# A change to a kernel

A Trainium2 kernel in raw Bass for eight cores. Each change is traced through the code before it is run; then its result is given, and at the end why.

## The inputs

From the reference program:

~~~python
D_MODEL = 1024
BATCH = 1
SEQ = 512
DEPTH = 2
N_A_LAYERS = DEPTH // 2
CONV_WIDTH = 3
PATTERNS = ((128, 1), (512, 4), (2048, 16))
N_GROUPS = len(PATTERNS)
H_G = 8
HEAD_DIM = 64
D_FF = 4 * D_MODEL
EPS = 1e-5
ALIBI_MAX_BIAS = 8.0
NEG_INF = -1e30
kernel_name = 'yoco_shortconv_dilated_attn_trunk'
_drawn_inputs = setup_inputs
def setup_inputs(seed: int = 0) -> dict:
    key = jax.random.key(seed)
    ks = jax.random.split(key, 14)
    n_a = N_A_LAYERS
    n_b = DEPTH - N_A_LAYERS
    qw = N_GROUPS * H_G * HEAD_DIM
    f32 = jnp.float32
    nrm = lambda k, shape: jax.random.normal(k, shape, f32)
    return {
        'x': nrm(ks[0], (BATCH, SEQ, D_MODEL)),
        'norm_mix': 1.0 + 0.05 * nrm(ks[1], (DEPTH, D_MODEL)),
        'norm_mlp': 1.0 + 0.05 * nrm(ks[2], (DEPTH, D_MODEL)),
        'w_a_in': nrm(ks[3], (n_a, D_MODEL, 3 * D_MODEL)) * D_MODEL ** -0.5,
        'conv_w': nrm(ks[4], (n_a, CONV_WIDTH, D_MODEL)) * CONV_WIDTH ** -0.5,
        'w_a_out': nrm(ks[5], (n_a, D_MODEL, D_MODEL)) * D_MODEL ** -0.5,
        'norm_kv': 1.0 + 0.05 * nrm(ks[6], (D_MODEL,)),
        'w_kv': nrm(ks[7], (D_MODEL, 2 * qw)) * D_MODEL ** -0.5,
        'w_q': nrm(ks[8], (n_b, D_MODEL, qw)) * D_MODEL ** -0.5,
        'w_o': nrm(ks[9], (n_b, H_G * HEAD_DIM, D_MODEL)) * (H_G * HEAD_DIM) ** -0.5,
        'w_up': nrm(ks[10], (DEPTH, D_MODEL, D_FF)) * D_MODEL ** -0.5,
        'w_down': nrm(ks[11], (DEPTH, D_FF, D_MODEL)) * (0.5 * D_FF ** -0.5),
        'norm_final': 1.0 + 0.05 * nrm(ks[12], (D_MODEL,)),
    }
def setup_inputs(seed=0):
    import zlib
    import numpy as np
    out = dict(_drawn_inputs(seed))
    spreads = {}
    factors = {'norm_kv': 4.213}
    for name, (base, spread) in spreads.items():
        noise = np.random.default_rng([zlib.crc32(name.encode()), seed]).standard_normal(out[name].shape)
        drawn = base * np.exp(spread * noise) if base else spread * noise
        out[name] = __import__('jax').numpy.asarray(drawn.astype(out[name].dtype))
    for name, factor in factors.items():
        out[name] = (out[name] * factor).astype(out[name].dtype)
    return out
~~~

## The kernel

This version passes the check below. Parts that the changes do not touch are left out, as marked.

~~~python
from contextlib import ExitStack
import concourse.bass as bass
from concourse import mybir
F32 = mybir.dt.float32
F32R = mybir.dt.float32r
ALU = mybir.AluOpType
ACT = mybir.ActivationFunctionType
AX = mybir.AxisListType
P = 128
SEQ = 512
D = 1024
KC = D // P
FF = 4 * D
FC = FF // P
N_GROUPS, H_G, HEAD = 3, 8, 64
# ... lines 16 to 18 left out
CLASSES = 4
# ... lines 20 to 22 left out
WINDOW, FAR, HALO = 256, 64, 2
MAIN = WINDOW + FAR
LAGGED = FAR - 1
COLS = MAIN + 2 * LAGGED + HALO
LAGS = HALO + MAIN
STRIP = WINDOW // CLASSES
PITCH = (COLS + 15) // 16 * 16
ZONE = 2 * STRIP
# ... lines 31 to 37 left out
PANEL = KC * P
RAW_RING = 12
LOOK = 4
HI_RING = LOOK + 2
HALF = PANEL // 2
IN0 = 0
OUT0 = IN0 + 3 * KC
UP0 = OUT0 + KC
DOWN0 = UP0 + FC
TILE_PANELS = KC // 2
# ... lines 48 to 56 left out
DOWN1 = UP1 + UP1_TILES * TILE_PANELS
N_PANELS = DOWN1 + FC
H_PLACES, XQ_PLACES = KC * COLS // PANEL, 2 * KC * ZONE // PANEL
# ... lines 60 to 67 left out
BANKS = 4
U_IN = 0
U_OUT = U_IN + 3 * KC
U_UP0 = U_OUT + KC
U_DOWN0 = U_UP0 + FC
U_Q = U_DOWN0 + KC
U_K = U_Q + N_GROUPS
U_V = U_K + N_K
# ... lines 76 to 84 stand in the diff
EPSC = SLOPES + H_G
SHARED = EPSC + 1
N_CONST = SHARED + HALO
STAT_WIDTHS = (COLS, MAIN)
STAT_TILES = (0, P, NEAR0, NEAR0 + P, Q0)
# ... lines 90 to 92 left out
ALL, TOP, BOTTOM = slice(0, P), slice(0, STRIP), slice(STRIP, P)
V_GROUPS = (1, 2, 0)
# ... lines 95 to 102 stand in the diff
def turn_at(t):
    pair, rest = divmod(t - FIRST_SCORES, PAIR_EVERY)
# ... lines 105 to 109 left out
        place = free.pop(0)
# ... lines 111 to 114 left out
class Steps:
    def __init__(self):
        self.n = 0
# ... lines 118 to 124 stand in the diff
        ctx.enter_context(nc.sbuf_tensor("slab", [P, (nc.sbuf_usable_end - base - 128) // 4], F32))
        end = nc.sbuf_usable_end - 64
        def place(name, shape, dt, offset):
            size = 4
            for n in shape:
                size *= n
            after = offset + (size + 31) // 32 * 32
# ... lines 132 to 137 stand in the diff
        assert after_h <= at
        xn_hi_rows, at = place("xn_hi", [KC, PITCH], F32R, at)
# ... lines 140 to 150 stand in the diff
        rstd2, at = place("rstd2", [COLS], F32, at)
        sq_sum, at = place("sq_sum", [COLS], F32, at)
        sq, at = place("sq", [COLS], F32, at)
        tmp, at = place("tmp", [2, MAIN], F32, at)
        tmp2, at = place("tmp2", [COLS], F32, at)
        cst, at = place("cst", [N_CONST], F32, at)
        ones, at = place("ones", [P], F32, at)
        idn, at = place("idn", [P], F32, at)
        ms, at = place("ms", [STAT_COLS], F32, at)
        roots, at = place("roots", [STAT_COLS], F32, at)
        ms1, at = place("ms1", [1], F32, at)
        root1, at = place("root1", [1], F32, at)
        rstd1_sq, at = place("rstd1_sq", [1], F32, at)
        ss1, at = place("ss1", [3], F32, at)
        ss_final, at = place("ss_final", [2], F32, at)
        ms_first, at = place("ms_first", [1], F32, at)
        ss_head, at = place("ss_head", [H_G], F32, at)
        rec, at = place("rec", [H_G], F32, at)
# ... lines 169 to 176 stand in the diff
        mixed, at = place("mixed", [MAIN], F32, at)
        assert at <= z_end
        xkv, at = place("xkv", [KC, 2, MAIN], F32R, x_area)
        xkv_hi, xkv_lo = (xkv[:, :, n, :] for n in range(2))
        xq_area = at
        xq_hi, at = place("xq_hi", [KC, ZONE], F32R, at)
        xq_lo, at = place("xq_lo", [KC, ZONE], F32R, at)
        xq_raw, _ = place("xq_raw", [XQ_PLACES, PANEL], F32, xq_area)
        xq_w_lo, after_xq = place("xq_w_lo", [XQ_PLACES, PANEL], F32R, xq_area)
        assert max(at, after_xq) <= x_end
        k_t, at = place("k_t", [PAIRS, SCORES], F32, z_area)
        q_tok, at = place("q_tok", [2, WIDTH], F32, at)
        q_t, at = place("q_t", [PAIRS, N_GROUPS, ZONE], F32, at)
        prob, at = place("prob", [P_RING, SCORES], F32, at)
        prob_t, at = place("prob_t", [H_G, SCORES], F32, at)
        v_sb, at = place("v_sb", [BLOCKS, WIDTH], F32, at)
        o_hi, at = place("o_hi", [PAIRS, ZONE], F32R, at)
        o_lo, at = place("o_lo", [PAIRS, ZONE], F32R, at)
        dist_area = at
        far_dist, at = place("far_dist", [SCORES], F32, at)
        h_q, at = place("h_q", [KC, ZONE], F32, at)
        strip_area = at
        third_strip, at = place("third_strip", [KC, 2, STRIP], F32R, at)
        strip_part, at = place("strip_part", [WIDTH], F32, at)
        key_part, at = place("key_part", [2, FAR_KEYS], F32, at)
        assert at <= z_end
        xn1_hi, at = place("xn1_hi", [KC, ZONE], F32R, x_area)
        xn1_lo, at = place("xn1_lo", [KC, ZONE], F32R, at)
        assert at <= xq_area
        z1_hi, at = place("z1_hi", [FC, ZONE], F32R, z_area)
        z1_lo, at = place("z1_lo", [FC, ZONE], F32R, at)
        relu1, at = place("relu1", [2, HALF], F32, at)
        zz, at = place("zz", [2, HALF], F32, at)
        h2, at = place("h2", [D], F32, at)
        h2_gained, at = place("h2_gained", [D], F32, at)
        h2_sq, at = place("h2_sq", [D], F32, at)
        final, at = place("final", [D], F32, at)
        assert at <= dist_area
        h1_t, at = place("h1_t", [D], F32, dist_area)
        assert at <= strip_area
        gfin, at = place("gfin", [D], F32, strip_area)
        assert at <= z_end
        score_banks = ctx.enter_context(nc.psum_tensor("score_banks", [P, 2 * HALF], F32))
        turn_banks = ctx.enter_context(nc.psum_tensor("turn_banks", [P, 2 * HALF], F32))
        banks = [ctx.enter_context(nc.psum_tensor(f"bank{n}", [P, HALF], F32)) for n in range(BANKS)]
# ... lines 222 to 231 stand in the diff
        hi_done, lo_done, panel_done = sem("hi_done"), sem("lo_done"), sem("panel_done")
        act_freed, dve_freed = sem("act_freed"), sem("dve_freed")
        xhi_done, xn_ready = sem("xhi_done"), sem("xn_ready")
        zhi_done, z_ready = sem("zhi_done"), sem("z_ready")
        xkvhi_done, xkv_ready, xqhi_done, xq_ready = (sem(n) for n in ("xkvhi_done", "xkv_ready", "xqhi_done",
                                                                       "xq_ready"))
        mixed_ready, h_ready = sem("mixed_ready"), sem("h_ready")
        sq_step, sq_ready = sem("sq_step"), sem("sq_ready")
        x_squared = sem("x_squared")
        ss_done, std_done, inv_ready, inv_spread = (sem(n) for n in ("ss_done", "std_done", "inv_ready", "inv_spread"))
        rstd_taken = sem("rstd_taken")
        dve_step = sem("dve_step")
# ... lines 244 to 254 left out
        zz_ready, zt_done, z1hi_done, z1_ready = sem("zz_ready"), sem("zt_done"), sem("z1hi_done"), sem("z1_ready")
        down_half = sem("down_half")
        h2_ready, h2_squared, msf_ready, stdf_done = (sem(n) for n in ("h2_ready", "h2_squared", "msf_ready",
                                                                       "stdf_done"))
        h2g_ready, invf_ready = sem("h2g_ready"), sem("invf_ready")
        out_ready, out_done = sem("out_ready"), sem("out_done")
        def freed(u):
            by_act = [(U_UP0, U_DOWN0), (U_PV - 2, U_PV), (U_UP1, U_DOWN1)]
            count = sum(max(0, min(u + 1, end) - begin) for begin, end in by_act)
            if any(begin <= u < end for begin, end in by_act):
                return act_freed, count
# ... lines 266 to 279 stand in the diff
                        for n in range(count)]
        lo_by_place = [ap[:, n, :] for ap, count in ((w_lo, RAW_RING), (h_lo, H_PLACES), (xq_w_lo, XQ_PLACES))
                       for n in range(count)]
        def panel_raw(p):
            return raw_by_place[places[p][0]]
        def panel_lo(p):
# ... lines 286 to 292 stand in the diff
            return BOTTOM if rows == TOP else TOP
        def other_tile(first):
            return STAT_TILES.index(P + Q0 - first)
# ... lines 296 to 301 left out
        def by_lag(ap):
            return ap.rearrange("p (n i) -> p n i", n=HALO)
# ... lines 304 to 307 left out
        def _(sp):
            def load(p):
                place, before, _ = places[p]
                if p == H_PLACES_FROM:
                    sp.wait_ge(hq_ready, KC)
                if p == XQ_PLACES_FROM:
# ... lines 314 to 330 stand in the diff
                load(p)
                if p == DOWN0 + RAW_RING:
                    sp.dma_start(idn[:, :], ident).then_inc(idn_ready, 16)
                if p == Q_P0 + RAW_RING:
                    sp.dma_start(far_dist[:, :], dist).then_inc(dist_ready, 16)
            sp.wait_ge(panel_done, UP1 + 1)
            sp.dma_start(gfin[:, :], gain_final).then_inc(gfin_ready, 16)
            for n, cols in enumerate(OUT_PIECES):
                sp.wait_ge(out_ready, n + 1)
                sp.dma_start(out_q[:, cols], final[:, cols]).then_inc(out_done, 16)
            sp.wait_ge(out_done, 16 * len(OUT_PIECES))
        @block.tensor
        def _(pe):
# ... lines 344 to 361 left out
            def sums_of_squares(n):
                pe.wait_ge(sq_ready, n + 1)
                if n:
                    pe.wait_ge(rstd_taken, n)
                pe.matmul(stat[:, 0:STAT_WIDTHS[n]], ones[:, :], sq_sum[:, 0:STAT_WIDTHS[n]], start=True,
                          stop=True).then_inc(ss_done, 1)
            def sorted_sums_of_squares():
                pe.wait_ge(sq_ready, 3)
                pe.wait_ge(rstd_taken, 2)
                for col, t in enumerate(STAT_TILES):
                    mm = pe.matmul(stat[:, col:col + 1], sq[:, t:t + P], ones[:, 0:1], start=col == 0,
                                   stop=col == STAT_COLS - 1, skip_group_check=True)
                mm.then_inc(ss_done, 1)
            def spread():
                pe.wait_ge(inv_ready, 1)
                for col in SPREAD_TILES:
                    t = STAT_TILES[col]
                    mm = pe.matmul(stat[:, t:t + P], roots[:, col:col + 1].broadcast_to([P, P]), idn[:, :],
                                   start=True, stop=True)
                mm.then_inc(inv_spread, 1)
            pe.wait_ge(ones_ready, 1)
# ... lines 383 to 425 stand in the diff
                              ready0=KC).then_inc(panel_done, 1)
                if n == 1:
                    sums_of_squares(1)
            for j in range(KC):
                u = U_DOWN0 + j
# ... lines 431 to 437 stand in the diff
                                  ready0=KC).then_inc(panel_done, 1)
            def turn_queries(g):
# ... lines 440 to 442 left out
                for pair in range(PAIRS):
                    cols = slice(pair * P, (pair + 1) * P)
                    mm = pe.transpose(turn_banks[:, cols], q_tok[:, g % 2, cols], idn[:, :])
                mm.then_inc(q_turned, 1)
            pe.wait_ge(idn_ready, 16)
# ... lines 448 to 454 stand in the diff
                    k = 2 * q + c
                    if g == 0:
                        pe.wait_ge(xq_ready, k + 1)
                    mm = tokens_still(p, bank(u)[:, :], xq_hi[:, k, :], xq_lo[:, k, :], halves[c], first=k == 0,
                                      last=k == KC - 1)
                mm.then_inc(panel_done, 1)
# ... lines 461 to 481 left out
            def turn_probs(n):
# ... lines 483 to 486 left out
                for b in range(BLOCKS):
                    mm = pe.transpose(turn_banks[:, b * P:(b + 1) * P], prob[:, n % P_RING, b * P:(b + 1) * P],
                                      idn[:, :])
                mm.then_inc(t_done, 1)
            def attention_steps(t):
                if turn_at(t) is not None:
                    turn_probs(turn_at(t))
                if scores_at(t) is not None:
                    scores(scores_at(t))
# ... lines 496 to 502 stand in the diff
                                  hi_ready=xkvhi_done if t == 0 else None,
                                  ready=xkv_ready if t == 0 else None).then_inc(panel_done, 1)
                else:
                    both = bank(u)[:, 0:2 * keys].rearrange("p (a b) -> p a b", a=2)
                    for k in range(KC):
# ... lines 508 to 510 left out
                        mm = pe.matmul(bank(u)[:, 0:keys], panel_lo(p)[:, w], xkv_hi[:, k, 0:keys], start=False,
                                       stop=k == KC - 1, skip_group_check=True)
                    mm.then_inc(panel_done, 1)
                if t == 1:
                    turn_queries(N_GROUPS - 1)
# ... lines 516 to 522 stand in the diff
                        pe.wait_ge(*freed(u - BANKS))
                    if (g, part) in V_STRIPS:
                        if q == 0:
                            pe.wait_ge(strip_ready, 2)
                        for c in range(2):
# ... lines 528 to 530 left out
                            mm = pe.matmul(bank(u)[:, :], both, panel_lo(p)[:, halves[c]], start=False,
                                           stop=k == KC - 1)
                        continue
                    for c in range(2):
                        k = 2 * q + c
                        mm = tokens_still(p, bank(u)[:, :], xkv_hi[:, k, tokens], xkv_lo[:, k, tokens], halves[c],
                                          first=k == 0, last=k == KC - 1)
# ... lines 538 to 545 left out
            def attend(pair):
                u = U_PV + pair
                pe.wait_ge(*freed(u - BANKS))
                if pair == 0:
                    pe.wait_ge(*freed(U_PV - 1))
                    pe.wait_ge(*freed(U_PV - 3))
                pe.wait_ge(t_used, 2 * pair + 2)
                for b in range(BLOCKS):
                    for e in range(2):
                        n = 2 * pair + e
                        mm = pe.matmul(bank(u)[e * HEAD:(e + 1) * HEAD, 0:ZONE], v_sb[:, b, n * HEAD:(n + 1) * HEAD],
                                       prob_t[:, n, b * P:(b + 1) * P], start=b == 0, stop=b == BLOCKS - 1)
                mm.then_inc(pv_done, 1)
# ... lines 559 to 565 stand in the diff
                    if last and part == 0:
                        mm.then_inc(wo_half, 1)
                mm.then_inc(panel_done, 1)
# ... lines 569 to 577 left out
            for j in range(KC):
                if j % (KC // 2) == 0:
                    pe.wait_ge(h1a_ready if j == 0 else h1b_ready, 1)
                mm = pe.transpose(turn_banks[:, j * P:(j + 1) * P], h1_t[:, j * P:(j + 1) * P], idn[:, :])
                if j % (KC // 2) == KC // 2 - 1:
                    mm.then_inc(h1_turned, 1)
            def turn_z(n):
# ... lines 585 to 589 left out
                for i in range(HALF // P):
                    c = n % 2 * HALF + i * P
                    mm = pe.transpose(turn_banks[:, c:c + P], zz[:, n % 2, i * P:(i + 1) * P], idn[:, :])
                mm.then_inc(zt_done, 1)
            for n in range(UP1_TILES):
                u = U_UP1 + n
# ... lines 596 to 602 stand in the diff
                            pe.wait_ge(xn1_ready, k + 1)
                        mm = tokens_still(p, bank(u)[:, :], xn1_hi[:, k, :], xn1_lo[:, k, :], halves[c], first=k == 0,
                                          last=k == KC - 1)
                    mm.then_inc(panel_done, 1)
                if n:
                    turn_z(n - 1)
# ... lines 609 to 615 stand in the diff
            for k in range(FC - SPLIT_END):
                down(k, 0)
                down(k, 1).then_inc(panel_done, 1)
                if k == TILE_PANELS - 1:
                    turn_z(UP1_TILES - 1)
            for k in range(FC - SPLIT_END, FC):
                mm = down(k, 0)
            mm.then_inc(down_half, 1)
            for k in range(FC - SPLIT_END, FC):
                down(k, 1).then_inc(panel_done, 1)
        @block.scalar
        def _(act):
# ... lines 628 to 634 stand in the diff
                return act.activation(out, in_, ACT.Copy, scale=cst[:, gain + j:gain + j + 1])
            def root(n, to, width):
                act.wait_ge(ss_done, n + 1)
                act.activation(to[:, 0:width], stat[:, 0:width], ACT.Sqrt, scale=1.0 / D,
# ... lines 639 to 666 stand in the diff
                    act.copy(z_hi[:, j, :], mixed[:, :]).then_inc(zhi_done, 1)
            for j in range(KC):
                act.wait_ge(*freed(U_OUT + j))
                gained(xn_hi[:, j, 0:MAIN], h[:, j, 0:MAIN], GMLP0, j).then_inc(xhi_done, 1)
                hi_part(OUT0 + j + LOOK)
            for n in range(FC):
                p, u = UP0 + n, U_UP0 + n
                act.wait_ge(panel_done, p + 1)
# ... lines 675 to 789 left out
            for part in range(2):
                cols = slice(part * HALF, (part + 1) * HALF)
                act.wait_ge(h2_ready, part + 1)
                act.activation(h2_sq[:, cols], h2[:, cols], ACT.Square,
                               accum_out=ss_final[:, part:part + 1]).then_inc(h2_squared, 1)
# ... lines 795 to 799 left out
        def _(dve):
            steps = Steps()
            def step(ins):
                ins.then_inc(dve_step, steps.add())
# ... lines 804 to 810 stand in the diff
                return dve.scalar_tensor_tensor(out=lo, in0=in_, scalar=cst[:, gain + j:gain + j + 1],
                                                in1=hi.bitcast(F32), op0=ALU.mult, op1=ALU.subtract)
            def inverse_roots(root, mean, sums, offset=EPS, apart=False):
                dve.tensor_scalar(mean, sums, 1.0 / D, offset, ALU.mult, ALU.add).then_inc(dve_step, steps.add())
# ... lines 815 to 820 left out
                ins = dve.tensor_scalar(mean, mean, -0.5, 1.5, ALU.mult, ALU.add)
# ... lines 822 to 824 left out
                return dve.tensor_tensor(root, root, mean, ALU.mult)
            def inverse_rms(n):
                cols = slice(0, STAT_WIDTHS[n])
                dve.wait_ge(std_done, n + 1)
# ... lines 829 to 890 stand in the diff
                                      cst[:, SHARED:SHARED + HALO], ALU.mult).then_inc(dve_step, steps.add())
                    step(dve.tensor_scalar(conv[:, 0, :], cu[:, HALO:HALO + MAIN], tap[0], None, ALU.mult))
                    for lag in (1, 2):
                        far = LAGS + (HALO - lag) * FAR
                        dve.scalar_tensor_tensor(out=conv[:, lag, 0:WINDOW], in0=cu[:, HALO - lag:HALO - lag + WINDOW],
                                                 scalar=tap[lag], in1=conv[:, lag - 1, 0:WINDOW], op0=ALU.mult,
                                                 op1=ALU.add).then_inc(dve_step, steps.add())
                        step(dve.scalar_tensor_tensor(out=conv[:, lag, WINDOW:], in0=cu[:, far:far + FAR],
# ... lines 899 to 906 stand in the diff
                    dve.tensor_tensor(mixed[:, :], conv[:, 2, :], gate[:, :], ALU.mult).then_inc(mixed_ready, 1)
                    dve.wait_ge(mixed_ready, j + 1)
# ... lines 909 to 916 stand in the diff
                dve.tensor_tensor(h[:, j, 0:MAIN], h[:, j, 0:MAIN], bank(u)[:, 0:MAIN],
                                  ALU.add).then_inc(dve_freed, 1)
                dve.wait_ge(*freed(u))
                dve.wait_ge(xhi_done, KC + j + 1)
                gained_lo(xn_lo[:, j, 0:MAIN], h[:, j, 0:MAIN], GMLP0, j, xn_hi[:, j, 0:MAIN]).then_inc(xn_ready, 1)
                lo_part(OUT0 + j + LOOK)
            for n in range(FC):
                p, u = UP0 + n, U_UP0 + n
                dve.wait_ge(*freed(u))
# ... lines 926 to 1101 left out
        def _(pool):
# ... lines 1103 to 1131 left out
            for n, part in enumerate((xkv_hi, xkv_lo)):
                pool.tensor_copy(third_strip[:, :, n, :], part[:, :, P:P + STRIP].bitcast(F32)).then_inc(strip_ready, 1)
# ... lines 1134 to 1136 left out
            for part in range(2):
                cols = slice(part * HALF, (part + 1) * HALF)
                pool.wait_ge(h2_ready, part + 1)
                pool.tensor_tensor(h2_gained[:, cols], h2[:, cols], gfin[:, cols], ALU.mult).then_inc(h2g_ready, 1)
# ... lines 1141 to 1147 stand in the diff
    lag_2, lag_1 = ([t - lag for t in far] for lag in (2, 1))
    shared = [0.0, 0.0]
    for n, t in enumerate((lag_2[0], lag_1[0])):
# ... lines 1151 to 1162 left out
        half = by_class[:FAR // 2]
        return P + a, [a + i for i in half] + [a + 1 + i for i in half], (2 * P, 3 * P), (a, a + 1)
    return a, [-1] * (FAR - a) + list(range(a)), (0, WINDOW), (a, a + 1)
def kernel(x, norm_mix, norm_mlp, w_a_in, conv_w, w_a_out, norm_kv, w_kv, w_q, w_o, w_up, w_down, norm_final):
# ... lines 1167 to 1171 left out
        np.asarray(a) for a in (x, norm_mix, norm_mlp, w_a_in, conv_w, w_a_out, norm_kv, w_kv, w_q, w_o,
                                w_up, w_down, norm_final))
    def blocks(w, row, col, rows=D, width=P):
        return w[row:row + rows, col:col + width].reshape(rows // P, P, width).transpose(1, 0, 2)
    panels = []
# ... lines 1177 to 1184 left out
    for pair in range(PAIRS):
        for g in range(N_GROUPS):
            panels.append(blocks(w_kv, 0, g * 2 * WIDTH + pair * P))
    for g in V_GROUPS:
        panels += [blocks(w_kv, 2 * q * P, (2 * g + 1) * WIDTH, 2 * P, HALF) for q in range(TILE_PANELS)]
    panels += [w_o[0][pair * P:(pair + 1) * P] for pair in range(PAIRS)]
# ... lines 1191 to 1199 stand in the diff
        consts[:, n * KC:(n + 1) * KC] = gain.reshape(KC, P).T
    consts[:, SLOPES:SLOPES + H_G] = [-(2.0 ** -(n + 1)) for n in range(H_G)]
    consts[:, EPSC] = EPS
    gain_final = np.ascontiguousarray(np.broadcast_to(norm_final, (P, D)))
    in_maps = []
    for core in range(N_CORES):
        start, far, _, _ = core_tokens(core)
        window = list(range(start, start + WINDOW))
# ... lines 1208 to 1217 stand in the diff
        far_keys = keys[:FAR_KEYS]
        table = []
        for g, seen_by in ((1, far_keys), (2, far_keys[P:] + far_keys[:P]),
                           (0, keys[NEAR0:NEAR0 + NEAR_KEYS])):
            key = np.array(seen_by)[None, :]
            far_by = queries - key
# ... lines 1224 to 1230 stand in the diff
    build(nc, in_maps[0])
    r = run_bass_kernel_spmd(nc, in_maps, core_ids=list(range(N_CORES)))
    out = np.zeros((1, SEQ, D), f)
    for core in range(N_CORES):
        start, _, (begin, end), classes = core_tokens(core)
        for strip, c in enumerate(classes):
            tokens = slice(begin + c, end, CLASSES)
            first = strip * STRIP + (begin + c - start - strip) // CLASSES
            out[0, tokens] = r.results[core]["out_q"][first:first + (end - begin) // CLASSES]
    return out
~~~

## The check

Each version is built for the chip and then run in the instruction-level simulator with its race detector on. The run must end, and the outputs must be finite and agree with the reference within bounds. A version can fail by a data race, a semaphore race, a deadlock, NaN or inf, wrong values, a read of memory that it has not written, or a refusal by the build. The simulator fills memory that was never written with NaN and refuses most reads of bytes that still belong to an earlier tile.

## Change 1, to the kernel above

~~~diff
--- before.py
+++ after.py
@@ -76,9 +76,10 @@
 U_PV = U_V + 2 * N_GROUPS
 U_UP1 = U_PV + PAIRS
 U_DOWN1 = U_UP1 + UP1_TILES
-EARLY, FIRST_BANKS = 4, 6
+EARLY, FIRST_BANKS = 6, 7
+PIECES = (0, 1, 3, 5, 7, KC)
 WARM_UP = 12
-AHEAD = EARLY + HI_RING
+AHEAD, LEAD, LEADS = EARLY + 3, 4, LOOK + 1
 MIX0, GMLP0, GKV, MIX1, GMLP1 = (n * KC for n in range(5))
 TAPS = 5 * KC
 SLOPES = TAPS + 3 * KC
@@ -95,8 +96,14 @@
 V_TILES = (((0, ALL, 0), (P, TOP, 1)), ((Q0, BOTTOM, 1), (0, ALL, 2)), ((NEAR0, ALL, 3), (NEAR0 + P, ALL, 4)))
 V_STRIPS = ((0, 1), (1, 0))
 P_RING = 4
+SUMS_AT = KC - 3
 SQUARES_AT, SPREAD_AT = 3, 8
 FIRST_SCORES, PAIR_EVERY, TURN_AFTER = N_GROUPS, 5, 3
+def part_after(n):
+    if n < LEAD:
+        return AHEAD + n
+    p = n + LEADS
+    return p if AHEAD + LEAD <= p < OUT0 + LOOK else None
 def scores_at(t):
     pair, rest = divmod(t - FIRST_SCORES, PAIR_EVERY)
     return pair if rest == 0 and 0 <= pair < PAIRS else None
@@ -118,7 +125,7 @@
     def add(self):
         self.n += 1
         return 1
-def yoco_core(nc, x_t, weights, consts, dist, gain_final, ident, out_q):
+def yoco_core(nc, x_t, first, weights, consts, dist, gain_final, ident, out_q):
     ctx = ExitStack()
     with ctx:
         base = (nc.sbuf_base + 63) // 64 * 64
@@ -132,6 +139,7 @@
             assert after <= end, (name, after - end)
             return nc.alloc_sbuf_tensor_at(name, [P, *shape], dtype=dt, offset=offset), after
         h, at = place("h", [KC, COLS], F32, base)
+        h_row, _ = place("h_row", [KC * COLS], F32, base)
         x_area = at
         h_raw, after_h = place("h_raw", [H_PLACES, PANEL], F32, base)
         h_lo, after_h = place("h_lo", [H_PLACES, PANEL], F32R, base)
@@ -140,11 +148,16 @@
         xn_lo_rows, x_end = place("xn_lo", [KC, PITCH], F32R, at)
         xn_hi, xn_lo = (rows[:, :, 0:COLS] for rows in (xn_hi_rows, xn_lo_rows))
         z_area = x_end
+        x_sq, at = place("x_sq", [KC, COLS], F32, z_area)
+        early_hi, early_end = place("early_hi", [KC, EARLY * P], F32R, at)
         z_hi, at = place("z_hi", [FC, MAIN], F32R, z_area)
+        assert early_end <= at
         z_lo_area = at
         z_lo, z_end = place("z_lo", [FC, MAIN], F32R, at)
         ring_area = z_end
         w_raw, _ = place("w_raw", [RAW_RING, PANEL], F32, ring_area)
+        early_raw, _ = place("early_raw", [KC * EARLY * P], F32, ring_area)
+        early_lo, _ = place("early_lo", [KC, EARLY * P], F32R, ring_area)
         w_lo, at = place("w_lo", [RAW_RING, PANEL], F32R, ring_area)
         w_hi, at = place("w_hi", [HI_RING, PANEL], F32R, at)
         rstd, at = place("rstd", [COLS], F32, at)
@@ -169,8 +182,6 @@
         mx, at = place("mx", [H_G], F32, at)
         negm, at = place("negm", [H_G], F32, at)
         scratch = z_lo_area + KC * MAIN * 4
-        x_sq, after_sq = place("x_sq", [KC, COLS], F32, z_area + KC * MAIN * 4)
-        assert after_sq <= z_lo_area
         cu, at = place("cu", [LAGS + HALO * FAR], F32, scratch)
         conv, at = place("conv", [3, MAIN], F32, at)
         gate, at = place("gate", [MAIN], F32, at)
@@ -222,10 +233,10 @@
         stat = turn_banks[:, HALF:]
         def sem(name):
             return ctx.enter_context(nc.semaphore(name))
-        half_ready = [sem(f"half_ready{n}") for n in range(EARLY)]
-        half_hi, half_lo = sem("half_hi"), sem("half_lo")
+        early_ready = [sem(f"early_ready{n}") for n in range(len(PIECES) - 1)]
+        early_hi_done, early_lo_done = sem("early_hi_done"), sem("early_lo_done")
         raw_ready = [sem(f"raw_ready{n}") for n in range(PLACES)]
-        x_ready = [sem(f"x_ready{n}") for n in range(KC)]
+        x_ready = [sem(f"x_ready{n}") for n in range(len(PIECES) - 1)]
         cst_ready, idn_ready, dist_ready, gfin_ready = (sem(n) for n in ("cst_ready", "idn_ready", "dist_ready",
                                                                          "gfin_ready"))
         ones_ready = sem("ones_ready")
@@ -266,14 +277,15 @@
             return dve_freed, u + 1 - count
         def bank(u):
             n = u % FIRST_BANKS
-            if u < U_OUT and n < 2:
-                return score_banks[:, n * HALF:(n + 1) * HALF]
+            if u < U_OUT and n in (0, 1, FIRST_BANKS - 1):
+                return (score_banks if n < 2 else turn_banks)[:, n % 2 * HALF:(n % 2 + 1) * HALF]
             return banks[(n if u < U_OUT else u) % BANKS]
         def held(u):
             if u < U_OUT:
                 return u - FIRST_BANKS
             if u < U_OUT + BANKS:
-                return max(t for t in range(U_OUT) if t % FIRST_BANKS >= 2 and t % FIRST_BANKS % BANKS == u % BANKS)
+                return max(t for t in range(U_OUT) if 2 <= t % FIRST_BANKS < FIRST_BANKS - 1
+                           and t % FIRST_BANKS % BANKS == u % BANKS)
             return u - BANKS
         places = panel_places()
         raw_by_place = [ap[:, n, :] for ap, count in ((w_raw, RAW_RING), (h_raw, H_PLACES), (xq_raw, XQ_PLACES))
@@ -286,7 +298,11 @@
             return lo_by_place[places[p][0]]
         def landed(p):
             place, _, uses = places[p]
-            return raw_ready[place], 16 * uses
+            return raw_ready[place], 16 * (uses - (place < EARLY))
+        def parts(p):
+            return p + 1 - EARLY
+        def piece(k):
+            return next(n for n, end in enumerate(PIECES[1:]) if k < end)
         def hi_slot(p):
             return p % HI_RING
         def other_half(rows):
@@ -314,17 +330,13 @@
                     sp.wait_ge(panel_done, K_P0)
                 if before is not None:
                     sp.wait_ge(panel_done, before + 1)
-                sp.dma_start(panel_raw(p), weights[p]).then_inc(raw_ready[place], 16)
-            def load_x(chunks):
-                for k in chunks:
-                    sp.dma_start(h[:, k, :], x_t[k]).then_inc(x_ready[k], 16)
-            def load_half(p, half, ready):
-                cols = slice(half * HALF, (half + 1) * HALF)
-                sp.dma_start(panel_raw(p)[:, cols], weights[p][:, cols]).then_inc(ready[p], 16)
+                sp.dma_start(panel_raw(p), weights[p - EARLY]).then_inc(raw_ready[place], 16)
             sp.dma_start(cst[:, :], consts).then_inc(cst_ready, 16)
-            for k in range(KC):
-                load_x([k])
-                load_half(k // 2, k % 2, raw_ready if k % 2 else half_ready)
+            for n, (begin, end) in enumerate(zip(PIECES, PIECES[1:])):
+                cols = slice(begin * COLS, end * COLS)
+                sp.dma_start(h_row[:, cols], x_t[:, cols]).then_inc(x_ready[n], 16)
+                cols = slice(begin * EARLY * P, end * EARLY * P)
+                sp.dma_start(early_raw[:, cols], first[:, cols]).then_inc(early_ready[n], 16)
             for p in range(EARLY, RAW_RING):
                 load(p)
             for p in range(RAW_RING, N_PANELS):
@@ -383,43 +395,41 @@
             for n in range(WARM_UP):
                 pe.matmul(stat[:, 0:P], ones[:, :], ones[:, :], start=True, stop=True)
             def early(k, n):
-                col = k % 2 * HALF + n * P
-                return k // 2, slice(col, col + P), MAIN if n % 3 == 2 else COLS
+                return slice(n * P, (n + 1) * P), bank(U_IN + n)[:, 0:MAIN if n % 3 == 2 else COLS]
             for k in range(KC):
-                pe.wait_ge(hi_done if k % 2 else half_hi, k // 2 + 1)
+                pe.wait_ge(early_hi_done, k + 1)
                 pe.wait_ge(xhi_done, k + 1)
                 for n in range(EARLY):
-                    p, w, width = early(k, n)
-                    pe.matmul(bank(U_IN + n)[:, 0:width], w_hi[:, p, w], xn_hi[:, k, 0:width], start=k == 0, stop=False)
+                    w, out = early(k, n)
+                    pe.matmul(out, early_hi[:, k, w], xn_hi[:, k, 0:out.shape[1]], start=k == 0, stop=False)
                 pe.wait_ge(xn_ready, k + 1)
                 for n in range(EARLY):
-                    p, w, width = early(k, n)
-                    pe.matmul(bank(U_IN + n)[:, 0:width], w_hi[:, p, w], xn_lo[:, k, 0:width], start=False, stop=False)
-                pe.wait_ge(lo_done if k % 2 else half_lo, k // 2 + 1)
+                    w, out = early(k, n)
+                    pe.matmul(out, early_hi[:, k, w], xn_lo[:, k, 0:out.shape[1]], start=False, stop=False)
+                pe.wait_ge(early_lo_done, k + 1)
                 for n in range(EARLY):
-                    p, w, width = early(k, n)
-                    mm = pe.matmul(bank(U_IN + n)[:, 0:width], panel_lo(p)[:, w], xn_hi[:, k, 0:width], start=False,
-                                   stop=k == KC - 1)
+                    w, out = early(k, n)
+                    mm = pe.matmul(out, early_lo[:, k, w], xn_hi[:, k, 0:out.shape[1]], start=False, stop=k == KC - 1)
                     if k == KC - 1:
                         mm.then_inc(panel_done, 1)
+                if k == SUMS_AT:
+                    sums_of_squares(0)
             for n in range(EARLY, 3 * KC):
                 p, u, width = IN0 + n, U_IN + n, MAIN if n % 3 == 2 else COLS
-                pe.wait_ge(lo_done, p + 1)
+                pe.wait_ge(lo_done, parts(p))
                 if held(u) >= 0:
                     pe.wait_ge(*freed(held(u)))
                 weights_still(p, bank(u)[:, 0:width], xn_hi, xn_lo, range(KC), slice(0, width)).then_inc(panel_done, 1)
-                if n == EARLY:
-                    sums_of_squares(0)
             for j in range(KC):
                 p, u = OUT0 + j, U_OUT + j
-                pe.wait_ge(lo_done, p + 1)
+                pe.wait_ge(lo_done, parts(p))
                 pe.wait_ge(*freed(held(u)))
                 weights_still(p, bank(u)[:, 0:MAIN], z_hi, z_lo, range(KC), slice(0, MAIN),
                               hi_ready=zhi_done if j == 0 else None,
                               ready=z_ready if j == 0 else None).then_inc(panel_done, 1)
             for n in range(FC):
                 p, u = UP0 + n, U_UP0 + n
-                pe.wait_ge(lo_done, p + 1)
+                pe.wait_ge(lo_done, parts(p))
                 pe.wait_ge(*freed(u - BANKS))
                 weights_still(p, bank(u)[:, 0:MAIN], xn_hi, xn_lo, range(KC), slice(0, MAIN),
                               hi_ready=xhi_done if n == 0 else None, ready=xn_ready if n == 0 else None,
@@ -431,7 +441,7 @@
                 pe.wait_ge(*freed(u - BANKS))
                 for q in range(FC // KC):
                     p = DOWN0 + j * (FC // KC) + q
-                    pe.wait_ge(lo_done, p + 1)
+                    pe.wait_ge(lo_done, parts(p))
                     weights_still(p, bank(u)[:, 0:MAIN], z_hi, z_lo, range(q * KC, (q + 1) * KC), slice(0, MAIN),
                                   first=q == 0, last=q == FC // KC - 1, hi_ready=zhi_done if j == 0 else None,
                                   ready=z_ready if j == 0 else None,
@@ -448,7 +458,7 @@
             for t in range(N_Q):
                 p, (g, q) = Q_P0 + t, divmod(t, TILE_PANELS)
                 u = U_Q + g
-                pe.wait_ge(lo_done, p + 1)
+                pe.wait_ge(lo_done, parts(p))
                 if q == 0:
                     pe.wait_ge(*freed(u - BANKS))
                 for c in range(2):
@@ -496,7 +506,7 @@
             for t in range(N_K):
                 p, u, g = K_P0 + t, U_K + t, t % N_GROUPS
                 first, keys = (NEAR0, NEAR_KEYS) if g == 0 else (0, FAR_KEYS)
-                pe.wait_ge(lo_done, p + 1)
+                pe.wait_ge(lo_done, parts(p))
                 pe.wait_ge(*freed(u - BANKS))
                 if g == 0:
                     weights_still(p, bank(u)[:, 0:keys], xkv_hi, xkv_lo, range(KC), slice(first, first + keys),
@@ -516,7 +526,7 @@
                 attention_steps(t)
             for t in range(N_V):
                 p, (g, q) = V_P0 + t, divmod(t, TILE_PANELS)
-                pe.wait_ge(lo_done, p + 1)
+                pe.wait_ge(lo_done, parts(p))
                 for part, (first, _, _) in enumerate(V_TILES[g]):
                     u, tokens = U_V + 2 * g + part, slice(first, first + P)
                     if q == 0:
@@ -559,7 +569,7 @@
             def project(pair):
                 p, last = WO0 + pair, pair == PAIRS - 1
                 pe.wait_ge(o_ready, pair + 1)
-                pe.wait_ge(lo_done, p + 1)
+                pe.wait_ge(lo_done, parts(p))
                 for part in range(2):
                     mm = tokens_still(p, score_banks[:, halves[part]], o_hi[:, pair, :], o_lo[:, pair, :], halves[part],
                                       first=False, last=last, skip_group_check=True)
@@ -596,7 +606,7 @@
                 pe.wait_ge(*freed(u - BANKS))
                 for q in range(TILE_PANELS):
                     p = UP1 + n * TILE_PANELS + q
-                    pe.wait_ge(lo_done, p + 1)
+                    pe.wait_ge(lo_done, parts(p))
                     for c in range(2):
                         k = 2 * q + c
                         if n == 0:
@@ -609,7 +619,7 @@
             for part in range(2):
                 pe.wait_ge(*freed(U_DOWN1 + part - BANKS))
             def down(k, part):
-                pe.wait_ge(lo_done, DOWN1 + k + 1)
+                pe.wait_ge(lo_done, parts(DOWN1 + k))
                 pe.wait_ge(z1_ready, k // (HALF // P) + 1)
                 return tokens_still(DOWN1 + k, bank(U_DOWN1 + part)[:, :], z1_hi[:, k, :], z1_lo[:, k, :], halves[part],
                                     first=k == 0, last=k == FC - 1)
@@ -628,7 +638,7 @@
             def hi_part(p):
                 if p < N_PANELS:
                     act.wait_ge(*landed(p))
-                    if p >= HI_RING:
+                    if p >= EARLY + HI_RING:
                         act.wait_ge(panel_done, p - HI_RING + 1)
                     act.copy(w_hi[:, hi_slot(p), :], panel_raw(p)).then_inc(hi_done, 1)
             def gained(out, in_, gain, j):
@@ -639,28 +649,22 @@
                                bias=cst[:, EPSC:EPSC + 1]).then_inc(std_done, 1)
             act.wait_ge(ones_ready, 1)
             act.activation(roots[:, 0:1], ones[:, 0:1], ACT.Sqrt)
-            def first_hi(p, half, ready, done):
-                cols = slice(half * HALF, (half + 1) * HALF)
-                act.wait_ge(ready[p], 16)
-                act.copy(w_hi[:, p, cols], panel_raw(p)[:, cols]).then_inc(done, 1)
-            def x_hi(chunks):
-                for k in chunks:
-                    act.wait_ge(x_ready[k], 16)
-                    gained(xn_hi[:, k, :], h[:, k, :], MIX0, k).then_inc(xhi_done, 1)
             act.wait_ge(cst_ready, 16)
             for k in range(KC):
-                x_hi([k])
-                if k % 2:
-                    first_hi(k // 2, 1, raw_ready, hi_done)
-                else:
-                    first_hi(k // 2, 0, half_ready, half_hi)
+                if k in PIECES:
+                    act.wait_ge(x_ready[piece(k)], 16)
+                gained(xn_hi[:, k, :], h[:, k, :], MIX0, k).then_inc(xhi_done, 1)
+                if k in PIECES:
+                    act.wait_ge(early_ready[piece(k)], 16)
+                cols = slice(k * EARLY * P, (k + 1) * EARLY * P)
+                act.copy(early_hi[:, k, :], early_raw[:, cols]).then_inc(early_hi_done, 1)
                 act.activation(x_sq[:, k, :], h[:, k, :], ACT.Square).then_inc(x_squared, 1)
             for p in range(EARLY, AHEAD):
                 hi_part(p)
             root(0, rstd, COLS)
             for n in range(3 * KC):
-                if n + LOOK >= AHEAD:
-                    hi_part(IN0 + n + LOOK)
+                if part_after(n) is not None:
+                    hi_part(part_after(n))
                 if n % 3 == 2:
                     j = n // 3
                     act.wait_ge(mixed_ready, j + 1)
@@ -804,7 +808,7 @@
                 dve.wait_ge(dve_step, steps.n)
             def lo_part(p):
                 if p < N_PANELS:
-                    dve.wait_ge(hi_done, p + 1)
+                    dve.wait_ge(hi_done, parts(p))
                     dve.tensor_tensor(panel_lo(p), panel_raw(p), w_hi[:, hi_slot(p), :].bitcast(F32),
                                       ALU.subtract).then_inc(lo_done, 1)
             def gained_lo(lo, in_, gain, j, hi):
@@ -829,62 +833,39 @@
                 step(inverse_roots(rstd[:, cols], rstd2[:, cols], stat[:, cols]))
                 step(dve.tensor_tensor(rstd2[:, cols], rstd[:, cols], rstd[:, cols], ALU.mult))
                 dve.sem_inc(rstd_taken, 1)
-            def evict_gate(u):
-                dve.tensor_tensor(gate[:, :], bank(u)[:, 0:MAIN], rstd[:, 0:MAIN], ALU.mult).then_inc(dve_freed, 1)
-            def first_lo(p, half, hi_ready, done):
-                cols = slice(half * HALF, (half + 1) * HALF)
-                dve.wait_ge(hi_ready, p + 1)
-                dve.tensor_tensor(panel_lo(p)[:, cols], panel_raw(p)[:, cols], w_hi[:, p, cols].bitcast(F32),
-                                  ALU.subtract).then_inc(done, 1)
-            def x_lo(chunks):
-                for k in chunks:
-                    dve.wait_ge(xhi_done, k + 1)
-                    gained_lo(xn_lo[:, k, :], h[:, k, :], MIX0, k, xn_hi[:, k, :]).then_inc(xn_ready, 1)
+            def add_squares(k):
+                dve.wait_ge(x_squared, k + 1)
+                return dve.tensor_tensor(sq_sum[:, :], sq_sum[:, :] if k > 1 else x_sq[:, 0, :], x_sq[:, k, :], ALU.add)
             dve.wait_ge(cst_ready, 16)
             for k in range(KC):
-                x_lo([k])
-                if k % 2:
-                    first_lo(k // 2, 1, hi_done, lo_done)
-                else:
-                    first_lo(k // 2, 0, half_hi, half_lo)
-            lo_part(EARLY)
-            for k in range(1, KC):
-                dve.wait_ge(x_squared, k + 1)
-                ins = dve.tensor_tensor(sq_sum[:, :], sq_sum[:, :] if k > 1 else x_sq[:, 0, :], x_sq[:, k, :], ALU.add)
-                if k < KC - 1:
-                    step(ins)
-            ins.then_inc(sq_ready, 1)
-            lo_part(EARLY + 1)
+                dve.wait_ge(xhi_done, k + 1)
+                gained_lo(xn_lo[:, k, :], h[:, k, :], MIX0, k, xn_hi[:, k, :]).then_inc(xn_ready, 1)
+                cols = slice(k * EARLY * P, (k + 1) * EARLY * P)
+                dve.wait_ge(early_hi_done, k + 1)
+                dve.tensor_tensor(early_lo[:, k, :], early_raw[:, cols], early_hi[:, k, :].bitcast(F32),
+                                  ALU.subtract).then_inc(early_lo_done, 1)
+                if k >= 2:
+                    step(add_squares(k - 1))
+            add_squares(KC - 1).then_inc(sq_ready, 1)
+            for p in range(EARLY, AHEAD):
+                lo_part(p)
+            inverse_rms(0)
             for n in range(3 * KC):
                 (j, part), u = divmod(n, 3), U_IN + n
                 tap = [cst[:, TAPS + k * KC + j:TAPS + k * KC + j + 1] for k in range(3)]
                 sums = bank(u)
                 dve.wait_ge(panel_done, IN0 + n + 1)
-                if n == 0:
-                    dve.tensor_copy(tmp2[:, :], sums[:, 0:COLS]).then_inc(dve_freed, 1)
-                    dve.wait_ge(*freed(u))
-                elif part == 0:
+                if part == 0:
                     dve.tensor_tensor(tmp2[:, :], sums[:, 0:COLS], rstd2[:, :], ALU.mult).then_inc(dve_freed, 1)
                     dve.wait_ge(*freed(u))
                 elif part == 1:
-                    times, ready = sums, dve_freed
-                    if j == 0:
-                        dve.tensor_tensor(tmp2[:, :], tmp2[:, :], sums[:, 0:COLS], ALU.mult).then_inc(dve_freed, 1)
-                        for p in range(EARLY + 2, AHEAD):
-                            lo_part(p)
-                        dve.wait_ge(*freed(u))
-                        inverse_rms(0)
-                        dve.wait_ge(panel_done, IN0 + n + 2)
-                        evict_gate(u + 1)
-                        times, ready = rstd2, dve_step
-                        steps.add()
                     body = COLS - HALO
-                    dve.tensor_tensor(cu[:, HALO:LAGS], tmp2[:, 0:MAIN], times[:, 0:MAIN],
+                    dve.tensor_tensor(cu[:, HALO:LAGS], tmp2[:, 0:MAIN], sums[:, 0:MAIN],
                                       ALU.mult).then_inc(dve_step, steps.add())
                     dve.tensor_tensor(by_lag(cu[:, LAGS:])[:, :, 1:], by_lag(tmp2[:, MAIN:body]),
-                                      by_lag(times[:, MAIN:body]), ALU.mult).then_inc(dve_step, steps.add())
-                    dve.tensor_tensor(cu[:, 0:HALO], tmp2[:, body:], times[:, body:COLS],
-                                      ALU.mult).then_inc(ready, 1)
+                                      by_lag(sums[:, MAIN:body]), ALU.mult).then_inc(dve_step, steps.add())
+                    dve.tensor_tensor(cu[:, 0:HALO], tmp2[:, body:], sums[:, body:COLS],
+                                      ALU.mult).then_inc(dve_freed, 1)
                     dve.wait_ge(dve_step, steps.n)
                     dve.wait_ge(*freed(u))
                     dve.tensor_tensor(by_lag(cu[:, LAGS:])[:, :, 0], cu[:, WINDOW:WINDOW + HALO],
@@ -899,8 +880,7 @@
                                                       scalar=tap[lag], in1=conv[:, lag - 1, WINDOW:], op0=ALU.mult,
                                                       op1=ALU.add))
                 else:
-                    if j:
-                        evict_gate(u)
+                    dve.tensor_tensor(gate[:, :], sums[:, 0:MAIN], rstd[:, 0:MAIN], ALU.mult).then_inc(dve_freed, 1)
                     dve.wait_ge(*freed(u))
                     if j:
                         dve.wait_ge(z_ready, j)
@@ -909,8 +889,8 @@
                     dve.wait_ge(zhi_done, j + 1)
                     dve.tensor_tensor(z_lo[:, j, :], mixed[:, :], z_hi[:, j, :].bitcast(F32),
                                       ALU.subtract).then_inc(z_ready, 1)
-                if n + LOOK >= AHEAD:
-                    lo_part(IN0 + n + LOOK)
+                if part_after(n) is not None:
+                    lo_part(part_after(n))
             for j in range(KC):
                 u = U_OUT + j
                 dve.wait_ge(panel_done, OUT0 + j + 1)
@@ -1141,7 +1121,7 @@
 def build(nc, arrays):
     ins = {n: nc.dram_tensor(n, a.shape, F32, kind="ExternalInput").ap() for n, a in arrays.items()}
     out_q = nc.dram_tensor("out_q", (ZONE, D), F32, kind="ExternalOutput").ap()
-    yoco_core(nc, ins["x_t"], ins["weights"], ins["consts"], ins["dist"], ins["gain_final"], ins["ident"], out_q)
+    yoco_core(nc, ins["x_t"], ins["first"], ins["weights"], ins["consts"], ins["dist"], ins["gain_final"], ins["ident"], out_q)
 def core_columns(core):
     start, far, _, _ = core_tokens(core)
     window = list(range(start, start + WINDOW))
@@ -1191,9 +1171,8 @@
     for n in range(UP1_TILES):
         panels += [blocks(w_up[1], 2 * q * P, n * HALF, 2 * P, HALF) for q in range(TILE_PANELS)]
     panels += [w_down[1][k * P:(k + 1) * P] for k in range(FC)]
-    weights = np.stack([p.reshape(P, PANEL) for p in panels])
-    first = weights[:EARLY].reshape(EARLY, P, KC, P).transpose(1, 2, 0, 3)
-    weights[:EARLY] = first.reshape(P, EARLY, PANEL).transpose(1, 0, 2)
+    first = np.stack([p.reshape(P, KC, P) for p in panels[:EARLY]], axis=2).reshape(P, KC * EARLY * P)
+    weights = np.stack([p.reshape(P, PANEL) for p in panels[EARLY:]])
     consts = np.zeros((P, N_CONST), f)
     gains = (norm_mix[0], norm_mlp[0], norm_kv, norm_mix[1], norm_mlp[1])
     for n, gain in enumerate(gains + tuple(conv_w[0])):
@@ -1208,10 +1187,10 @@
         columns, shared = core_columns(core)
         consts = consts.copy()
         consts[:, SHARED:SHARED + HALO] = shared
-        x_t = np.zeros((KC, P, COLS), f)
+        x_t = np.zeros((P, KC, COLS), f)
         for c, t in enumerate(columns):
             if 0 <= t < SEQ:
-                x_t[:, :, c] = x[0, t].reshape(KC, P)
+                x_t[:, :, c] = x[0, t].reshape(KC, P).T
         keys = far + [t for r in range(2) for t in window[r::CLASSES]]
         keys += [t for i in range(2, WINDOW, CLASSES) for t in window[i:i + 2]]
         queries = np.array(keys[Q0:Q0 + ZONE])[:, None]
@@ -1224,7 +1203,7 @@
             seen = (key >= 0) & (far_by >= 0) & (far_by <= P * DILATIONS[g]) & (far_by % DILATIONS[g] == 0)
             table.append(np.where(seen, far_by, MASKED))
         in_maps.append({
-            "x_t": x_t, "weights": weights, "consts": consts, "dist": np.concatenate(table, axis=1).astype(f),
+            "x_t": x_t.reshape(P, KC * COLS), "first": first, "weights": weights, "consts": consts, "dist": np.concatenate(table, axis=1).astype(f),
             "gain_final": gain_final, "ident": np.eye(P, dtype=f),
         })
     nc = bacc.Bacc("TRN2", target_bir_lowering=False, num_devices=1)
~~~

### Trace

1. The hunks, in order.
- Constants: EARLY=6, FIRST_BANKS=7, PIECES, AHEAD=9, LEAD=4, LEADS=5.
- `SUMS_AT`=5 and `part_after` are added.
- `first` becomes a DRAM argument. `h_row` aliases `h`, `x_sq` moves to `z_area`, and `early_hi`, `early_raw` and `early_lo` are new.
- Semaphores: `early_ready` and `x_ready` have 5 each; `early_hi_done` and `early_lo_done` are added.
- `bank` and `held` gain `turn_banks` half 0. `landed` and `parts` shift counts.
- SP loads by piece. PE has a new early loop, with sums inside it.
- ACT: new first loop and `part_after`.
- DVE: squares move into the first loop, and the j=0 special case goes.
- Host: `first`, `weights` and `x_t` are laid out anew.

2. Sizes. COLS=320+126+2=448 and MAIN=320. `x_sq` takes 8*448=3584 floats. `early_hi` takes 8*768=6144 more and ends at 9728; `z_hi` has 32*320=10240, so the assert holds. `early_raw` and `early_lo` take 6144 floats, exactly ring places 0 to 5 of 12. Everything aliases existing space, so the total does not grow.

3. Host layout. `np.stack(..., axis=2)` of (128,8,128) panels gives (P,KC,6,128). Chunk k starts at 768k and panel n at 128n inside it, matching `slice(n * P, (n + 1) * P)` in `early_hi[:, k, w]`. `weights[p - EARLY]` picks panel p. `x_t` (P,KC,COLS) flattened matches `h[:, k, :]`. The later host rebinding of `first` comes after the maps are built.

4. Piece waits. Bounds 0,1,3,5,7,8. ACT waits at k=0,1,3,5,7 on pieces 0,1,2,3,4, each of which covers k up to the next bound. k=2 reads piece 1, already awaited at k=1. Each semaphore gets one DMA and one increment of 16. DVE reads `h` after `xhi_done` and `early_raw` after `early_hi_done`, so it inherits the landing. Its in-place write to `early_lo` also follows ACT's read.

5. Do ring reloads overwrite early data too soon? The printed `before + 1` guard on place q<6 names the early panel that the place count stands for, q. Place 0 holds floats 0 to 1023: chunk 0 and part of chunk 1, for all six panels. `panel_done`≥1 fires on the k=7 matmul of n=0. Matmuls complete in program order (the Trainium skill's TensorE page), so chunks 0 and 1 are read by then. Place 4 (4096 to 5119) holds chunks 5 and 6, also finished. Place 5 (5120 to 6143) holds the end of chunk 6 and all of chunk 7, and needs `panel_done`≥6, the last early matmul. The spread layout is therefore covered.

6. Counts. `landed` for place 0's second use gives 16*(2-1)=16, right because the early DMA no longer touches `raw_ready`. Places 6 to 11 give 16. `hi_done` and `lo_done` now start at panel 6, and `parts(6)`=1. Every printed `lo_done` wait uses `parts`. `hi_part(12)` reuses slot 0, last held by panel 6, and waits `panel_done`≥7; panels 6 to 11 fill slots 0 to 5 for the first time.

7. Coverage of `part_after`. n=0..3 gives 9..12; n=4..7 gives None; n=8 gives 13; n=22 gives 27; n=23 gives 28, outside the bound, None. The OUT loop begins at 28. With 6 to 8 made before, each panel is split once, in order.

8. Can PE stall for ever at k=5? `sums_of_squares(0)` waits `sq_ready`≥1, which DVE raises after `add_squares(7)`. That needs ACT's and DVE's k=6,7 work, which waits only on DMAs and on each other, not on PE. PE idles, then goes on. ACT's panels 6 to 8 need only landed DMAs; `root` then gets `ss_done`, and `inverse_rms(0)` gets `std_done`. No cycle forms.

9. Main loop. Panel 6 has no holder; panels 7 and 8 need units 0 and 1 freed. Panel 9 needs split 9 (after n=0) and unit 2 freed. Panel 12 needs split 12 after n=3, whose hi waits for panel 6. Panel 13 needs split 13 after n=8, whose hi waits `panel_done`≥8; DVE at n=8 has 9. At n=22, hi 27 waits 22. At n=2, ACT makes hi 11 before waiting for `mixed_ready`, and DVE's `zhi_done` wait follows that. The order advances throughout.

10. PSUM. Units 0 to 5 take score halves 0 and 1, then `banks` 2,3,0,1; unit 6 takes `turn_banks[:, 0:512]`. `stat` is the other 2 KiB half. The PSUM page limits a start's clearing to the output's own bank, so the open early sums survive the statistic at k=5. `held`: 24→18, 25→19, 26→23, 27→17, agreeing with bank residues 0,1,2,3 (t%7=4,5,2,3). DVE's reads of unit 6 and ACT's reads of `stat` are in different banks.

11. Does z overwrite squares still being read? `z_hi[:, 0..7]` occupies floats 0 to 2559, inside `x_sq`. The last read, `add_squares(7)`, raises `sq_ready`; PE then raises `ss_done`, which ACT awaits in `root` before any z write. `early_hi` starts at 3584, clear of these z rows; later rows come after its matmuls.

12. DVE arithmetic. `step(add_squares(k - 1))` at k=2..7 adds squares 1 to 6, each awaited, then 7 raises `sq_ready`. The sum is complete. `rstd2` is awaited by `step` before n=0, so tmp2=sums*rstd2 and cu=tmp2*sums carries the square once. Part 1 has one PSUM input. Each part increments `dve_freed` once, so n=0,1,2 give 1,2,3. `gate` for j=0 uses the finished `rstd`, and its old contents are released by the `mixed_ready` wait for later j.

13. Operands: 448 fp32 columns fit one bank, F32R stationary slices are 128 wide, and `early_lo` uses the same subtract form as `panel_lo`. Bodies of `panel_places` and `weights_still` are left out; no printed line conflicts with them.

14. The riskiest new access is the reload of ring places that hold chunks of all six early panels. It is closed by `sp.wait_ge(panel_done, before + 1)` with in-order matmuls. The `x_sq` overlap is closed by `root`'s wait on `ss_done`. No fault is met, so the run should end with matching values.

Verdict before the run: it passes the check (chance of passing: 88 in 100).

### Result

The version read memory that it had not written, or went out of bounds.

~~~text
RuntimeError: Attempt to read data for sbuf tensor h_49 (id: 7) accessed memory that's potentially conflicting with
  - h_row_50 (line 140, 
~~~

## Trying a fix

The message, cut after "line 140, ", says a read through `h_49` touched bytes potentially conflicting with `h_row_50`. The change placed `h_row` at `base`, the offset of `h`, and loads the input by `sp.dma_start(h_row[:, cols], x_t[:, cols])`. The first reader, `gained(xn_hi[:, k, :], h[:, k, :], MIX0, k)`, waits for the landing but names `h`, so the bytes still belong to `h_row`. The trace checked that the flattened layouts agree, not which tensor owned the bytes. The repair has to write through `h`: the DMA can target `h[:, begin:end, :]` with the same run of `x_t` split into chunks and columns, and `h_row` goes. Redirecting readers would touch each use of `h` that reads the loaded x. `early_raw`, `early_lo` and `early_hi` share bytes with other tensors too, but each is written and read under its own name.

~~~diff
--- before.py
+++ after.py
@@ -140,5 +140,4 @@
             return nc.alloc_sbuf_tensor_at(name, [P, *shape], dtype=dt, offset=offset), after
         h, at = place("h", [KC, COLS], F32, base)
-        h_row, _ = place("h_row", [KC * COLS], F32, base)
         x_area = at
         h_raw, after_h = place("h_raw", [H_PLACES, PANEL], F32, base)
@@ -335,5 +334,6 @@
             for n, (begin, end) in enumerate(zip(PIECES, PIECES[1:])):
                 cols = slice(begin * COLS, end * COLS)
-                sp.dma_start(h_row[:, cols], x_t[:, cols]).then_inc(x_ready[n], 16)
+                sp.dma_start(h[:, begin:end, :],
+                             x_t[:, cols].rearrange("p (k c) -> p k c", k=end - begin)).then_inc(x_ready[n], 16)
                 cols = slice(begin * EARLY * P, end * EARLY * P)
                 sp.dma_start(early_raw[:, cols], first[:, cols]).then_inc(early_ready[n], 16)
~~~

The DMA now gives the bytes to `h`, the name that every printed reader uses. Both sides have shape P by `end - begin` by `COLS`, with the same flat order, so values, piece waits and counts stay, and no space is added. The split uses the rearrange form already printed for `both`. The remaining risk is a second fault hidden behind this early stop, in the early panels' overlaps or the shifted counts with left-out bodies; the recount found none. Chance of passing: 86 in 100.

The patched version passed the check.

The run confirms that one name for writer and readers satisfies the check, and that the early panels, shifted counts and bank rotation pass with it. The DMA moves the same bytes to the same addresses after the same waits, so the patch only quiets the check; the patched version was not run on a chip. It gives up only the `h_row` alias, adds no wait, and no other printed place needs the same mend.

## Why change 1 failed

The deciding rule is the checker's, from the stated check: most reads of bytes that still belong to another tile are refused, whatever wait precedes them. Before the change, `sp.dma_start(h[:, k, :], x_t[k])` wrote under the readers' name. By the code, a chip would find the same values at the same addresses after the same waits, so only the checker objects. The failing version was not run on a chip.

The trace in hindsight. Step 3 checked only layout: "`x_t` (P,KC,COLS) flattened matches `h[:, k, :]`". Step 4 said "DVE reads `h` after `xhi_done`" and treated landing order as sufficient. Step 2 let the new aliases go with "Everything aliases existing space". None asked under which name the bytes were written.

The printed lines answer it: the new load of x writes through `h_row`, the old `sp.dma_start(h[:, k, :], x_t[k])` is deleted, and the printed readers use `h`. Beside the stated refusal of bytes belonging to an earlier tile, that settles it.

Step 14's "No fault is met" is therefore false, and the ring reload was not the riskiest new access. Step 13's "no printed line conflicts" speaks only of the left-out bodies of `panel_places` and `weights_still`, and the failure does not contradict it. The patched version leaves the ring places, the `held` values and the semaphore counts as the trace recounted them, and it passed.

To carry over. When a change adds a second allocation over a buffer and moves a DMA to the new name, check that every read of those bytes uses the name that wrote them. Equal addresses and a correct semaphore wait do not satisfy this checker; a slice or a `rearrange` view of the original tensor keeps the name.
